# A change to a kernel

A Trainium2 kernel in raw Bass. Each change is traced through the code before it is run; then its result is given, and at the end why.

## The inputs

From the reference program:

~~~python
D_MODEL = 1024
BATCH = 1
SEQ = 512
DEPTH = 1
DEC_BATCH = 8
DEC_SEQ = 1
PAST_LEN = 4096
PAGE_SIZE = 128
HG_HEADS = 8
HG_FDIM = 64
HG_IDIM = 64
HG_W = HG_HEADS * HG_FDIM
HG_IW = HG_HEADS * HG_IDIM
RET_HEADS = 4
RET_DK = 128
RET_DV = 128
RET_QW = RET_HEADS * RET_DK
RET_VW = RET_HEADS * RET_DV
D_FF = 2816
CONV_W = 3
PLE_DIM = 256
CHUNK = 64
ROPE_BASE = 10000.0
EPS = 1e-6
IN_SPLITS = (HG_W, HG_W, HG_IW, HG_IW, RET_QW, RET_QW, RET_VW, RET_VW, D_MODEL, D_MODEL)
IN_COLS = 2 * HG_W + 2 * HG_IW + 2 * RET_QW + 2 * RET_VW + 2 * D_MODEL
kernel_name = 'hybrid_hgrn2_retention_convffn_step'
_drawn_inputs = setup_inputs
def setup_inputs(seed: int = 0) -> dict:
    key = jax.random.key(seed)
    ks = jax.random.split(key, 24)
    def nrm(k, shape, scale):
        return jax.random.normal(k, shape, jnp.float32) * scale
    def gain(k, shape):
        return 1.0 + 0.05 * jax.random.normal(k, shape, jnp.float32)
    return {
        'x_prompt': nrm(ks[0], (BATCH, SEQ, D_MODEL), 1.0),
        'x_sample': nrm(ks[1], (DEC_BATCH, DEC_SEQ, D_MODEL), 1.0),
        'state_hgrn': nrm(ks[2], (DEPTH, DEC_BATCH, HG_HEADS, HG_FDIM, HG_IDIM), 0.5),
        'state_ret': nrm(ks[3], (DEPTH, DEC_BATCH, RET_HEADS, RET_DK, RET_DV), 1.0),
        'state_conv': nrm(ks[4], (DEPTH, DEC_BATCH, CONV_W - 1, D_FF), 1.0),
        'p_prompt': nrm(ks[5], (DEPTH, BATCH, SEQ, PLE_DIM), 1.0),
        'p_sample': nrm(ks[6], (DEPTH, DEC_BATCH, DEC_SEQ, PLE_DIM), 1.0),
        'lb_logits': nrm(ks[7], (DEPTH + 1, HG_W), 0.5),
        'w_in': nrm(ks[8], (DEPTH, D_MODEL, IN_COLS), D_MODEL ** -0.5),
        'g_mix': gain(ks[9], (DEPTH, D_MODEL)),
        'g_hg_out': gain(ks[10], (DEPTH, HG_IW)),
        'g_ret_out': gain(ks[11], (DEPTH, RET_VW)),
        'w_br_hg': nrm(ks[12], (DEPTH, HG_IW, D_MODEL), HG_IW ** -0.5),
        'w_br_ret': nrm(ks[13], (DEPTH, RET_VW, D_MODEL), RET_VW ** -0.5),
        'w_out': nrm(ks[14], (DEPTH, D_MODEL, D_MODEL), D_MODEL ** -0.5),
        'g_ffn': gain(ks[15], (DEPTH, D_MODEL)),
        'w_up': nrm(ks[16], (DEPTH, D_MODEL, 2 * D_FF), D_MODEL ** -0.5),
        'conv_w': nrm(ks[17], (DEPTH, CONV_W, D_FF), CONV_W ** -0.5),
        'conv_b': nrm(ks[18], (DEPTH, D_FF), 0.01),
        'w_down': nrm(ks[19], (DEPTH, D_FF, D_MODEL), D_FF ** -0.5),
        'g_ple': gain(ks[20], (DEPTH, D_MODEL)),
        'w_ple': nrm(ks[21], (DEPTH, PLE_DIM, D_MODEL), PLE_DIM ** -0.5),
        'w_ple_gate': nrm(ks[22], (DEPTH, D_MODEL, D_MODEL), D_MODEL ** -0.5),
        'g_final': gain(ks[23], (D_MODEL,)),
    }
def setup_inputs(seed=0):
    import zlib
    import numpy as np
    out = dict(_drawn_inputs(seed))
    spreads = {}
    factors = {'g_hg_out': 3.11, 'g_ret_out': 3.579, 'conv_b': 8.0, 'g_ple': 26.488}
    for name, (base, spread) in spreads.items():
        noise = np.random.default_rng([zlib.crc32(name.encode()), seed]).standard_normal(out[name].shape)
        drawn = base * np.exp(spread * noise) if base else spread * noise
        out[name] = __import__('jax').numpy.asarray(drawn.astype(out[name].dtype))
    for name, factor in factors.items():
        out[name] = (out[name] * factor).astype(out[name].dtype)
    return out
~~~

## The kernel

This version passes the check below. Parts that the changes do not touch are left out, as marked.

~~~python
import concourse.bass as bass
from concourse import mybir
from contextlib import ExitStack
NT = 512
NS = 8
TT = NT + NS
HT = TT // 2
DM = 1024
DC = DM // 128
CH = 128
NCH = NT // CH
LV = 7
# ... lines 13 to 16 left out
WMAX = FC // 2 * 128
# ... lines 18 to 25 left out
    def __init__(self, eng, sem, after=None):
        self.eng, self.sem, self.base, self.k, self.it, self.per = eng, sem, 0, 0, 0, 0
        self.after = after
    def loop(self, it, per):
        self.base, self.k, self.it, self.per = self.base + self.k, 0, it, per
    def end(self, rounds):
        assert self.k == self.per, (self.k, self.per)
        self.base, self.k, self.it, self.per = self.base + rounds * self.per, 0, 0, 0
# ... lines 34 to 39 left out
def hybrid_layer(nc, x_prompt, x_sample, state_hgrn, state_ret, state_conv, p_prompt, p_sample,
# ... lines 41 to 44 left out
    fp, fr, u32 = mybir.dt.float32, mybir.dt.float32r, mybir.dt.uint32
    ALU, ACT = mybir.AluOpType, mybir.ActivationFunctionType
    MUL, ADD, SUB = ALU.mult, ALU.add, ALU.subtract
# ... lines 48 to 50 left out
    win_v, wbh_v, wbr_v, wout_v = tiles(w_in), tiles(w_br_hg), tiles(w_br_ret), tiles(w_out)
    wup_v, wdn_v, wpl_v, wpg_v = tiles(w_up), tiles(w_down), tiles(w_ple), tiles(w_ple_gate)
    COL = {n: i for n, i in zip(("hq", "hf", "hi", "hg", "rq", "rk", "rv", "rg"), range(0, 32, 4))}
    COL.update(ga=32, gb=40)
# ... lines 55 to 57 left out
    def at(name, shape, off, dt=fp):
        size = 4
        for n in shape[1:]:
            size *= n
        assert off + size <= 212832, (name, off + size)
        return nc.alloc_sbuf_tensor_at(name, shape, dt, offset=base + off)
# ... lines 64 to 75 left out
    raw = [r(f"raw{i}", [128, WMAX]) for i in range(2)]
    whi = [r(f"whi{i}", [128, WMAX], fr) for i in range(2)]
    wlo = [r(f"wlo{i}", [128, WMAX], fr) for i in range(2)]
# ... lines 79 to 84 left out
    ones128 = r("ones128", [128, 128])
    ones1024 = r("ones1024", [128, 128])
    vc = r("vc", [128, 136])
    lbt = r("lbt", [128, 6, 4])
    eps = r("eps", [128, 1])
    ssx = r("ssx", [128, 8])
    ot = r("ot", [128, 512])
    ident = cst[:, offs["ident"]:offs["ident"] + 128]
# ... lines 93 to 102 left out
    xah = r("xah", [128, DC, TT], fr)
    xal = r("xal", [128, DC, TT], fr)
# ... lines 105 to 120 left out
    AR0 = r.at
# ... lines 122 to 144 left out
    r = Region(T0, r.at)
# ... lines 146 to 150 left out
    ktk = at("ktk", [128, 512], r.at)
    sgf = r("sgf", [128, TT])
    rst = r("rst", [128, 4, 128])
    ss = at("ss", [128, 8, 64], r.at)
    zq = [at(f"zq{i}", [128, 4, 2, CH // 2], o)
          for i, o in enumerate((T0 + 10400, r.at + 2048, r.at - 2048, T0 + 3 * TT * 4))]
    rsm = r("rsm", [128, 8, 128])
# ... lines 158 to 168 stand in the diff
    ahl = at("ahl", [128, 4, TT], G0, fr)
    arh = at("arh", [128, 4, TT], G0 + 8 * TT * 4, fr)
    arl = at("arl", [128, 4, TT], AG0, fr)
    A0, B0, H0 = 49152, 49152 + 91520, 49152 + 91520 + 33280
    r = Region(A0, B0)
# ... lines 174 to 176 left out
    xbh = r("xbh", [128, DC, TT], fr)
    xbl = r("xbl", [128, DC, TT], fr)
    r = Region(H0, 212832)
    hT = r("hT", [128, DC, TT])
# ... lines 181 to 202 left out
    yT = r("yT", [128, DC, TT])
    ytok = r("ytok", [128, 5, DM])
    rt = r("rt", [128, 5])
    ctx = ExitStack()
    with ctx:
        def sem(name):
            return ctx.enter_context(nc.semaphore(name))
        acc = [ctx.enter_context(nc.psum_tensor(f"acc{i}", [128, 2, 512], fp)) for i in range(2)]
        lvb = ctx.enter_context(nc.psum_tensor("lvb", [128, 2, 512], fp))
        ob = ctx.enter_context(nc.psum_tensor("ob", [128, 512], fp))
        mb = ctx.enter_context(nc.psum_tensor("mb", [128, 512], fp))
# ... lines 214 to 219 stand in the diff
        lv_full = sem("lv_full")
        zq_ready = sem("zq_ready")
        sc_full = sem("sc_full")
        merged = sem("merged")
        lv_free = [sem(f"lv_free{i}") for i in range(2)]
        misc_full = sem("misc_full")
        misc_free = sem("misc_free")
        ident_loaded = sem("ident_loaded")
        const_loaded = sem("const_loaded")
        vec_loaded = sem("vec_loaded")
        x_loaded = [sem(f"x_loaded{i}") for i in range(5)]
        set_up = sem("set_up")
# ... lines 232 to 241 stand in the diff
        lb_exp = sem("lb_exp")
        xt_stored = sem("xt_stored")
        sig_ready = sem("sig_ready")
        f_done = sem("f_done")
        swapped = sem("swapped")
# ... lines 247 to 305 left out
        def unit(sec, k, it):
            return it * 4 + (SEC[sec][0] + k)
        def parts(sec, k, it, per=4):
            return it * per + (SEC[sec][1] + k)
        def tidx(sec, k, it, per=4):
            return it * (per // 2) + (SEC[sec][2] + k) // 2
        def two(ap):
            return ap.rearrange("p (a b) -> p a b", a=2)
        def ps2(t, lo=0, hi=128):
            return acc[t % 2][lo:hi, :, 0:HT]
        def m4(ap):
# ... lines 317 to 324 stand in the diff
            xp = x_prompt[0].rearrange("(i p) n -> p i n", p=128)
            sp.dma_start(xtok[0:NS, 4, :], x_sample[:, 0, :]).then_inc(x_loaded[4], 16)
            for i in range(NCH):
                sp.dma_start(xtok[:, i, :], xp[:, i, :]).then_inc(x_loaded[i], 16)
            for src, b, row in ((g_mix[0], 0, 8), (lb_logits, 0, 0), (g_ffn[0], 0, 16), (g_ple[0], 0, 24),
                                (g_final, 0, 32), (g_hg_out[0], 0, 40), (g_ret_out[0], 0, 44),
                                (conv_w[0], 1, 0), (conv_b[0], 1, 66)):
                rows = src.rearrange("(c p) -> c p", p=128) if len(src.shape) == 1 \
                    else src.rearrange("i (c p) -> (i c) p", p=128)
                sp.dma_start(vrow[row:row + rows.shape[0], b, :], rows).then_inc(vec_loaded, 16)
            def load(sec, k, it, srcs):
                u = unit(sec, k, it)
                sp.wait_ge(lo_ready, u + 1)
                if len(srcs) == 1:
                    n = (srcs[0].shape[1] + 1) // 2
                    srcs = [srcs[0][:, 0:n], srcs[0][:, n:]]
                at0 = 0
                for src in srcs:
                    n = src.shape[1]
                    dst = raw[k % 2][:, at0 * 128:(at0 + n) * 128].rearrange("p (c n) -> p c n", n=128)
                    sp.dma_start(dst, src).then_inc(raw_loaded[k % 2], 16)
                    at0 += n
            for sec, names in (("A", ("hq", "hf")), ("V", ("hi", "hg"))):
# ... lines 348 to 355 stand in the diff
                for k, n in enumerate(("rq", "rk", "rv", "rg")):
                    load("B", k, it, [win_v[:, :, it + COL[n], :]])
            with sp.Fori(0, 4) as it:
                for k in range(4):
                    load("C", k, it, [win_v[:, :, it * 2 + (COL["ga" if k % 2 == 0 else "gb"] + k // 2), :]])
            with sp.Fori(0, 2) as it:
                for k in range(4):
                    load("D", k, it, [wbh_v[:, :, it * 4 + k, :], wbr_v[:, :, it * 4 + k, :]])
            sp.wait_ge(h_loaded, 16)
            sp.dma_start(ptok[:, 0:NCH, :], p_prompt[0, 0].rearrange("(i p) n -> p i n", p=128)).then_inc(p_loaded, 16)
            sp.dma_start(ptok[0:NS, 4, :], p_sample[0, :, 0, :]).then_inc(p_loaded, 16)
            sp.dma_start(conv_sample[0, :, 0, :], state_conv[0, :, 1, :]).then_inc(stored, 16)
            with sp.Fori(0, 2) as it:
# ... lines 369 to 376 left out
            for it in range(2):
                for k in range(4):
                    load("H", k, it, [wpg_v[:, :, it * 4 + k, :], wpl_v[:, :, it * 4 + k, :]])
                if it == 0:
                    for b in range(2):
                        sp.wait_ge(lv_free[b], L_H // 2)
                    sp.dma_start(conv_prompt[0, 0], csr[0:2, :]).then_inc(stored, 16)
                    sp.dma_start(conv_sample[0, :, 1, :], csr[2:10, :]).then_inc(stored, 16)
            yp = y_prompt[0].rearrange("(i p) n -> p i n", p=128)
            for i in range(5):
                for b in range(2):
                    sp.wait_ge(y_scaled[b], i + 1)
                if i < NCH:
                    sp.dma_start(yp[:, i, :], ytok[:, i, :]).then_inc(stored, 16)
                else:
                    sp.dma_start(y_sample[:, 0, :], ytok[0:NS, 4, :]).then_inc(stored, 16)
            sp.wait_ge(xt_stored, 16)
            sp.wait_ge(ss_stored, 80)
            sp.wait_ge(rsm_stored, 80)
            sp.wait_ge(stored, 16 * 11)
        @block.tensor
        def _(pe):
            def taken():
                pe.sem_inc(pe_passed, 1)
            def level(n):
                return lvb[:, n % 2, :]
            def wait_level(base, k, it, per):
                pe.wait_ge(lv_free[k % 2], it * (per // 2) + (base + k) // 2)
            def wait_misc(base, k, it, per):
                pe.wait_ge(misc_free, it * per + (base + k))
            def product(sec, k, it, slot, tile, chunks, w0, xh, xl, first=True, last=True, tper=4,
                        wait_unit=True, chunk_wait=None, into=None):
                if wait_unit:
                    pe.wait_ge(hi_ready, unit(sec, k, it) + 1)
                    pe.wait_ge(lo_ready, unit(sec, k, it) + 3)
                if first and into is None:
                    pe.wait_ge(acc_free[tile % 2], tidx(sec, tile, it, tper))
                sums = acc[tile % 2] if into is None else into
                n = len(chunks)
                for i, c in enumerate(chunks):
                    if chunk_wait:
                        chunk_wait(c)
                    w = slice((w0 + i) * 128, (w0 + i + 1) * 128)
                    for q, (wt, xx) in enumerate(((whi, xh), (whi, xl), (wlo, xh))):
                        for b in range(2):
                            mm = pe.matmul(sums[:, b, 0:HT], wt[slot][:, w],
                                           xx[:, c, b * HT:(b + 1) * HT],
                                           start=first and i == 0 and q == 0,
                                           stop=last and i == n - 1 and q == 2)
                if last or len(chunks) == FC // 2:
                    mm.then_inc(part_done, 1)
# ... lines 428 to 490 stand in the diff
                    mm = pe.transpose(lvb[:, 0, i * 128:(i + 1) * 128], hiT[:, i * 128:(i + 1) * 128], ident)
                mm.then_inc(v_full, 1)
                pe.transpose(lvb[0:NS, 1, 0:128], hiT[:, NT:TT], ident).then_inc(v_full, 1)
            for it in range(2):
                for k in range(4):
                    if it == 0 and k == 0:
                        def columns_split(c):
                            if c == 4:
                                pe.wait_ge(lo_ready, 3)
# ... lines 500 to 516 stand in the diff
                    if k % 2:
                        pe.wait_ge(acc_free[0], tidx("V", k - 1, it) + 1)
                        pe.wait_ge(v_taken, it * 4 + k)
                        v_transposes()
            def scores(use, it):
                levels = [l for l in (2 * use, 2 * use + 1) if l < LV]
# ... lines 523 to 525 left out
                if use == 3:
                    for c in range(4):
                        for r in range(2):
                            rows = slice(64 * r, 64 * r + 64)
# ... lines 530 to 541 left out
            def halves(k, it, between):
                product("B", k, it, k % 2, k, range(4), 0, xah, xal, last=False)
                between()
                product("B", k, it, k % 2, k, range(4, 8), 4, xah, xal, first=False, wait_unit=False)
            with pe.Fori(0, 4) as it:
# ... lines 547 to 557 left out
                mm.then_inc(misc_full, 1)
# ... lines 559 to 573 left out
                mm.then_inc(misc_full, 1)
                def head_squares():
                    pe.wait_ge(sq_ready, it + 1)
                    wait_misc(M_B, 2, it, 4)
                    pe.matmul(mb[:], blk64, sq[:], start=True, stop=True).then_inc(misc_full, 1)
# ... lines 579 to 589 left out
                mm.then_inc(misc_full, 1)
# ... lines 591 to 651 left out
            with pe.Fori(0, 2) as it:
                for k in range(4):
                    product("E", k, it, k % 2, k, C8, 0, xah, xal,
                            chunk_wait=(lambda c: pe.wait_ge(mix_lo, c + 2)) if k == 0 else None)
# ... lines 656 to 675 left out
            def half_sum(k, it):
                if k < 2:
                    pe.wait_ge(ac_lo, FC // (2 - k) + 1)
                product("G", k, it, k % 2, k // 2, range(11 * (k % 2), 11 * (k % 2) + 11), 0, ach, acl,
                        first=k % 2 == 0, last=k % 2 == 1, tper=2)
# ... lines 681 to 694 left out
            def wait_bank(n):
                pe.wait_ge(lv_free[n % 2], L_Y // 2 + n // 2)
            def y_tile(j, n):
# ... lines 698 to 703 left out
                mm.then_inc(lv_full, 1)
            for j in range(DC):
# ... lines 706 to 711 left out
                if j == 1:
                    for b in range(2):
                        pe.wait_ge(lv_free[b], L_Y // 2)
                product("H", k, it, k % 2, 2 * k, C8, 0, xbh, xbl, tper=8,
                        chunk_wait=wait_tile if j == 0 else None, into=lvb if j == 1 else None)
                product("H", k, it, k % 2, 2 * k + 1, range(2), 8, pxh, pxl, tper=8, wait_unit=False)
# ... lines 718 to 734 left out
            token_sums(tg, True).then_inc(misc_full, 1)
            y_tile(7, 7)
        @block.scalar
        def _(act):
            step = Steps(act, act_s)
            act.sem_inc(ss_stored, 16)
            act.sem_inc(rsm_stored, 16)
            def taken():
                act.sem_inc(act_passed, 1)
            def hi(sec, k, it, size=None):
                act.wait_ge(raw_loaded[k % 2], it * 64 + 32 * ((SEC[sec][0] + k) // 2 + 1))
                n = size or SIZE[sec]
                act.activation(whi[k % 2][:, 0:n], raw[k % 2][:, 0:n], ACT.Copy).then_inc(hi_ready, 1)
            def done(sec, k, it, per=4):
                act.wait_ge(part_done, parts(sec, k, it, per) + 1)
            def ahead(sec, k, it, nxt=None):
                if k < 2:
                    hi(sec, k + 2, it)
                elif nxt is None:
                    hi(sec, k - 2, it + 1)
                else:
                    hi(nxt, k - 2, 0)
            act.dma_start(cst[:, 0:offs["cos"]], consts[:, 0:offs["cos"]]).then_inc(ident_loaded, 16)
            act.wait_ge(set_up, 4)
            act.activation(ssx[:, 5:6], eps[:], ACT.Sqrt)
# ... lines 760 to 779 stand in the diff
            act.sem_inc(v_taken, 1)
            for it in range(2):
                for k in range(4):
                    done("A", k, it)
                    ahead("A", k, it, "V" if it else None)
# ... lines 785 to 791 left out
            def branch_hi(t, it, n):
                act.wait_ge(a_done, it + (n + 1))
                taken()
                act.activation(chunk(t, it), m4(ot[:]), ACT.Copy).then_inc(ah_hi, 1)
            def pad_queries(l, it):
# ... lines 797 to 801 left out
                for p in range(2):
                    rows = slice(64 * p, 64 * p + 64)
                    src = lq[l % 4][rows].rearrange("k c (b two h) -> k c b two h", two=2, h=hb)[:, :, :, 1, :]
                    dst = zq[l % 4][rows, :, p, :].rearrange("k c (b h) -> k c b h", h=hb)
                    ins = act.activation(dst, src, ACT.Copy)
                ins.then_inc(zq_ready, 1)
            for it in range(2):
                for k in range(4):
                    done("V", k, it)
                    ahead("V", k, it)
                    if k % 2 == 0:
                        act.wait_ge(v_full, it * 4 + (k + 1))
                        act.activation(two(hiT[:]), ps2(0), ACT.Copy).then_inc(acc_free[0], 1)
                    else:
# ... lines 816 to 818 left out
                        cols = slice(it * 256 + 128 * (k // 2), it * 256 + 128 * (k // 2) + 128)
                        act.activation(vhg[:, :, cols], m4(lvb[:, 0, :]), ACT.Copy).then_inc(v_taken, 1)
                        act.wait_ge(v_full, it * 4 + (k + 2))
                        taken()
                        act.activation(v8h[:, cols], lvb[0:NS, 1, 0:128], ACT.Copy).then_inc(v_taken, 1)
# ... lines 824 to 827 left out
            act.activation(ones128r[:], ones128[:], ACT.Copy).then_inc(sums_ready, 1)
            act.wait_ge(v_taken, 9)
            act.dma_start(vs_dram[0], v8h[:]).then_inc(vs_stored, 16)
            def hgrn_chunk(it, last=False):
                act.wait_ge(misc_full, it * 4 + (M_B - 2))
                taken()
                act.activation(vst[:], vhg[:, it, :], ACT.Copy).then_inc(vst_ready, 1)
                act.wait_ge(ss_stored, it * 16 + 16)
                act.wait_ge(misc_full, it * 4 + M_B)
# ... lines 837 to 840 left out
                for k, scale in ((0, 1.0), (1, KSCALE)):
# ... lines 842 to 847 left out
                    if k == 0:
                        act.wait_ge(vs_stored, 16)
                        for h2 in range(2):
                            v = vs_dram[0, :, bass.ds(it * 128 + 64 * h2, 64)]
                            act.dma_start(vb[64 * h2:64 * h2 + 64, 0:512].rearrange("k (b v) -> k b v", b=NS),
                                          v.unsqueeze(0).broadcast_to([64, NS, 64])).then_inc(vb_loaded, 16)
# ... lines 854 to 969 left out
            def ffn(it, nxt=None, first=False):
                for k in range(4):
# ... lines 972 to 977 left out
                    if k % 2 == 0:
# ... lines 979 to 981 left out
                        act.activation(cv[:, 0:NT], ab[k // 2][:, 0:NT], ACT.Identity,
                                       scale=vc[:, bass.ds(it * 2 + (48 + k // 2), 1)],
                                       bias=vc[:, bass.ds(it * 2 + (48 + 3 * FC + k // 2), 1)]).then_inc(c_first, 1)
# ... lines 985 to 989 left out
                    else:
                        act.wait_ge(act_ready, it * 2 + (k // 2 + 2))
                        taken()
                        act.activation(ach[:, it * 2 + k // 2, :], gg[:], ACT.Copy).then_inc(ac_hi, 1)
# ... lines 994 to 997 left out
            def down(it, nxt=None):
                for k in range(4):
# ... lines 1000 to 1003 left out
                    if nxt and k < 3:
                        w = min(512, FF - 2 * k * 512)
                        act.wait_ge(lv_full, L_S + 2 * k + 1)
                        act.activation(csr[:, 2 * k * 512:2 * k * 512 + w], lvb[0:10, 0, 0:w],
                                       ACT.Copy).then_inc(lv_free[0], 1)
# ... lines 1009 to 1013 left out
            def y_copy(j, n):
                act.wait_ge(lv_full, L_Y + n + 1)
                act.activation(ytok[:, 0:NCH, j * 128:(j + 1) * 128], m4(lvb[:, 0, :]), ACT.Copy)\
                    .then_inc(lv_free[0], 1)
            for j in range(DC):
# ... lines 1019 to 1031 left out
                act.activation(yT[:, j, :], hT[:, j, :], ACT.Copy, scale=vc[:, 32 + j:33 + j]).then_inc(y_ready, 1)
# ... lines 1033 to 1036 left out
            act.wait_ge(misc_full, M_G + 1)
            act.activation(rt[:, 0:4], mb[:, 0:4], ACT.Sqrt, bias=eps[:])
            act.activation(rt[0:NS, 4:5], mb[0:NS, 4:5], ACT.Sqrt, bias=eps[0:NS]).then_inc(misc_free, 1)
            act.wait_ge(rt_ready, 1)
            act.wait_ge(lv_free[1], L_Y // 2 + 3)
            act.wait_ge(ys_taken, 1)
            for i in range(5):
                n = 128 if i < 4 else NS
                act.activation(ytok[0:n, i, 0:YSPLIT], ytok[0:n, i, 0:YSPLIT], ACT.Copy,
                               scale=rt[0:n, i:i + 1]).then_inc(y_scaled[0], 1)
        @block.vector
        def _(dve):
            def taken():
# ... lines 1050 to 1055 stand in the diff
                dve.wait_ge(hi_ready, unit(sec, k, it) + 1)
                n = SIZE[sec]
                dve.tensor_tensor(wlo[k % 2][:, 0:n], raw[k % 2][:, 0:n], whi[k % 2][:, 0:n].bitcast(fp),
                                  SUB).then_inc(lo_ready, 1)
            def done(sec, k, it, per=4):
                dve.wait_ge(part_done, parts(sec, k, it, per) + 1)
            def ahead(sec, k, it, nxt=None):
                if k < 2:
                    lo(sec, k + 2, it)
                elif nxt is None:
                    lo(sec, k - 2, it + 1)
# ... lines 1067 to 1120 stand in the diff
            step(dve.tensor_tensor(lbt[:, 3, :], lbt[:, 1, :], lbt[:, 5, :], MUL))
            step(dve.tensor_scalar(lbt[:, 4, :], lbt[:, 3, :], -1.0, 1.0, MUL, ADD))
# ... lines 1123 to 1128 stand in the diff
                    j = it * 2 + k // 2
                    if k % 2 == 0:
                        dve.wait_ge(sig_ready, it * 2 + (k // 2 + 1))
                        dve.tensor_tensor(two(qT[:, j, :]), ps2(0), two(sg[k // 2][:]), MUL).then_inc(acc_free[0], 1)
                    else:
                        dve.wait_ge(acc_free[1], tidx("A", k, it) + 1)
                        dve.tensor_scalar(fT[:, j, :], sgf[:], lbt[:, 4, bass.ds(it * 2 + k // 2, 1)],
                                          lbt[:, 3, bass.ds(it * 2 + k // 2, 1)], MUL, ADD).then_inc(f_done, 1)
            with dve.Fori(0, 2) as it:
                for k in range(4):
                    done("V", k, it)
                    ahead("V", k, it)
# ... lines 1141 to 1148 left out
            def merge(use, it):
                for n in (2 * use, 2 * use + 1):
# ... lines 1151 to 1153 left out
                    if n == LV:
                        dve.copy_predicated(
                            sfull[:], ident.bitcast(u32).unsqueeze(1).broadcast_to([128, 8, CH]),
                            lvb[:, 1, 0:8].unsqueeze(2).broadcast_to([128, 8, CH])).then_inc(merged, 1)
                        continue
                    hb = 1 << n
                    dst = sfull[:].rearrange("s e (b two h) -> s e b two h", two=2, h=hb)
                    on = msk[:, n * 64:(n + 1) * 64].rearrange("s (b h) -> s b h", h=hb).unsqueeze(1)\
                        .broadcast_to([128, 8, 64 // hb, hb])
                    src = lvb[:, n % 2, :].rearrange("s (e b h) -> s e b h", e=8, h=hb)
                    dve.copy_predicated(dst[:, :, :, 1, :], on, src).then_inc(merged, 1)
            def rotate(dst, k, it):
                step(dve.tensor_tensor(xs[k][:], xs[k][:], sinT, MUL))
                dve.wait_ge(acc_free[k], tidx("B", k, it) + 1)
                dve.tensor_tensor(dst, dst, xs[k][:], ADD).then_inc(rot_done, 1)
            def chunk(t, c):
                return t[:, :, bass.ds(c * CH, CH)]
            def gate_outputs(gate, it, n, per=1):
                step(dve.reciprocal(rs[:], rs[:]))
                dve.wait_ge(ah_lo, it * per + (n + 1))
                dve.tensor_tensor(ot[:], ob[:], rs[:], MUL).then_inc(o_free, 1)
                dve.wait_ge(o_free, it + (n + 2))
                dve.tensor_tensor(m4(ot[:]), m4(ot[:]), chunk(gate, it), MUL).then_inc(a_done, 1)
            def branch_lo(t_lo, t_hi, it, n):
                dve.wait_ge(ah_hi, it + (n + 1))
                dve.tensor_tensor(chunk(t_lo, it), m4(ot[:]), chunk(t_hi, it).bitcast(fp), SUB).then_inc(ah_lo, 1)
# ... lines 1180 to 1235 left out
            with dve.Fori(0, 4) as it:
# ... lines 1237 to 1264 left out
                cols = qT[:, it, NT:TT], qr[:, it, NT:TT]
# ... lines 1266 to 1338 left out
            def ffn(it, nxt=None, first=False):
                for k in range(4):
# ... lines 1341 to 1361 left out
                    else:
# ... lines 1363 to 1366 left out
                        dve.tensor_tensor(acl[:, j, :], gg[:], ach[:, j, :].bitcast(fp), SUB).then_inc(ac_lo, 1)
# ... lines 1368 to 1373 left out
            def down(it, nxt=None):
                for k in range(4):
# ... lines 1376 to 1381 left out
                    if nxt and k < 3:
                        n = 2 * k + 1
                        w = min(512, FF - n * 512)
                        dve.wait_ge(lv_full, L_S + n + 1)
                        dve.tensor_copy(csr[:, n * 512:n * 512 + w], lvb[0:10, 1, 0:w]).then_inc(lv_free[1], 1)
# ... lines 1387 to 1390 left out
            def y_copy(j, n):
                dve.wait_ge(lv_full, L_Y + n + 1)
                dve.tensor_copy(ytok[:, 0:NCH, j * 128:(j + 1) * 128], m4(lvb[:, 1, :])).then_inc(lv_free[1], 1)
            for j in range(DC):
# ... lines 1395 to 1410 left out
                if j == 4:
                    dve.tensor_copy(ytok[0:NS, 4, 0:512], ob[0:NS, :]).then_inc(ys_taken, 1)
            dve.wait_ge(h_new, DC + 1)
            dve.tensor_tensor(tg[:], hT[:, DC - 1, :], hT[:, DC - 1, :], MUL).then_inc(sq_last, 1)
            dve.wait_ge(misc_free, M_G + 1)
            dve.reciprocal(rt[:, 0:4], rt[:, 0:4])
            dve.reciprocal(rt[0:NS, 4:5], rt[0:NS, 4:5]).then_inc(rt_ready, 1)
            dve.wait_ge(rt_ready, 1)
            dve.wait_ge(lv_free[0], L_Y // 2 + 4)
            dve.wait_ge(lv_full, L_Y + 8)
            for i in range(5):
                n = 128 if i < 4 else NS
                if i < 4:
                    last, from_sbuf = lvb[:, 1, i * 128:(i + 1) * 128], 896
                else:
                    last, from_sbuf = ob[0:NS, :], 512
                dve.tensor_scalar(ytok[0:n, i, YSPLIT:from_sbuf], ytok[0:n, i, YSPLIT:from_sbuf], rt[0:n, i:i + 1],
                                  None, MUL)
                dve.tensor_scalar(ytok[0:n, i, from_sbuf:], last, rt[0:n, i:i + 1], None, MUL).then_inc(y_scaled[1], 1)
        @block.gpsimd
        def _(pool):
            def taken():
                pool.sem_inc(pool_passed, 1)
            step = Steps(pool, pool_s, taken)
            for first in (act_ready, ssq_ready):
# ... lines 1436 to 1441 stand in the diff
            def first_level(c):
                step(pool.tensor_tensor(lk[0][:], one[:].unsqueeze(2).broadcast_to([128, 4, CH]), chunk(fT, c), SUB))
                pool.tensor_tensor(lq[0][:], chunk(qT, c), chunk(fT, c), MUL)
                pool.tensor_tensor(qk[:], chunk(qT, c), lk[0][:], MUL).then_inc(prep, 1)
            def next_level(l, c=None):
# ... lines 1447 to 1464 left out
            def outer(k, w, n):
                pool.wait_ge(vb_loaded, n)
                v = vb[:, 0:NS * w].rearrange("k (b v) -> k b v", b=NS)
                pool.tensor_tensor(v, v, k.unsqueeze(2).broadcast_to([128, NS, w]), MUL).then_inc(outer_ready, 1)
# ... lines 1469 to 1478 left out
            def hgrn(it, last=False):
# ... lines 1480 to 1484 left out
                pool.wait_ge(misc_free, it * 4 + M_B)
                taken()
                pool.tensor_tensor(qz[:], qT[:, it, NT:TT].unsqueeze(1).broadcast_to([128, 2, NS]),
                                   headsel.unsqueeze(2).broadcast_to([128, 2, NS]), MUL).then_inc(smp_staged, 1)
# ... lines 1489 to 1509 left out
            with pool.Fori(0, 4) as it:
                pool.wait_ge(misc_free, it * 4 + M_C)
# ... lines 1512 to 1558 left out
def shape_tables():
# ... lines 1560 to 1579 left out
    offs, at = {}, 0
# ... lines 1581 to 1613 left out
~~~

## The check

Each version is built for the chip and then run in the instruction-level simulator with its race detector on. The run must end, and the outputs must be finite and agree with the reference within bounds. A version can fail by a data race, a semaphore race, a deadlock, NaN or inf, wrong values, a read of memory that it has not written, or a refusal by the build. The simulator fills memory that was never written with NaN and refuses most reads of bytes that still belong to an earlier tile.

## Change 1, to the kernel above

~~~diff
--- before.py
+++ after.py
@@ -158,11 +158,14 @@
     sqh = r("sqh", [128, 512], fr)
     r = Region(G0, 212832)
     xtok = at("xtok", [128, 5, DM], G1)
-    xnr = r("xnr", [128, 5, DM])
+    xnr = r("xnr", [128, DM])
+    xn = r("xn", [128, DC, NT])
     dg = r("dg", [NS, NS])
     vrow = r("vrow", [128, 2, 128])
     xstg = at("xstg", [128, DC, TT], AR0)
     xsm = at("xsm", [128, DC, NS], AR0 + 16640 + 2048)
+    rbt = at("rbt", [128, NCH, 128], AR0 + 16640 + 2048 + 256)
+    bcs = at("bcs", [128, NCH, 128], AR0 + 16640 + 2048 + 256 + 2048)
     gab = at("gab", [128, 2 * DC, TT], G1)
     assert G1 + 16 * TT * 4 <= AG0
     ahh = at("ahh", [128, 4, TT], G0 + 4 * TT * 4, fr)
@@ -214,6 +217,7 @@
         raw_loaded = [sem(f"raw_loaded{i}") for i in range(2)]
         hi_ready = sem("hi_ready")
         lo_ready = sem("lo_ready")
+        hi_half = sem("hi_half")
         lo_half = sem("lo_half")
         part_done = sem("part_done")
         acc_free = [sem(f"acc_free{i}") for i in range(2)]
@@ -232,10 +236,15 @@
         x_sq = sem("x_sq")
         x_root = sem("x_root")
         x_scale = sem("x_scale")
+        x_raw = sem("x_raw")
+        x_copied = [sem(f"x_copied{i}") for i in range(2)]
+        x_rows = sem("x_rows")
+        x_spread = sem("x_spread")
+        spread_copied = sem("spread_copied")
+        x_first = sem("x_first")
         x_norm = sem("x_norm")
         xs_ready = sem("xs_ready")
         x_diag = sem("x_diag")
-        x_tile = sem("x_tile")
         xa_hi = sem("xa_hi")
         xa_lo = sem("xa_lo")
         vec_ready = sem("vec_ready")
@@ -317,8 +326,11 @@
             return ap.rearrange("p (a b) -> p a b", a=4)
         def state(h2):
             return sbd[64 * h2:64 * h2 + 64, :, 64 * h2:64 * h2 + 64]
-        def x_bank(j):
-            return (ob[:], acc[1][:, 0, :], acc[1][:, 1, :], lvb[:, 0, :], lvb[:, 1, :], mb[:])[j % 6]
+        def raw_bank(n):
+            return (lvb[:, 0, :], lvb[:, 1, :], acc[1][:, 0, :], acc[1][:, 1, :],
+                    lvb[:, 0, :], lvb[:, 1, :], ob[:], mb[:])[n]
+        def spread_bank(i):
+            return acc[0][:, 0, i * 128:(i + 1) * 128]
         block = ctx.enter_context(nc.Block())
         @block.sync
         def _(sp):
@@ -348,8 +360,8 @@
                 with sp.Fori(0, 2) as it:
                     for k in range(4):
                         load(sec, k, it, [win_v[:, :, it * 2 + (COL[names[k % 2]] + k // 2), :]])
-            for b in range(2):
-                sp.wait_ge(lv_free[b], 4)
+            sp.wait_ge(x_copied[0], 7)
+            sp.wait_ge(x_copied[1], 1)
             sp.wait_ge(misc_free, 1)
             sp.dma_start(xt_dram, xstg[:]).then_inc(xt_stored, 16)
             with sp.Fori(0, 4) as it:
@@ -428,63 +440,50 @@
             C8 = range(DC)
             def keep_busy(n):
                 for _ in range(n):
-                    pe.matmul(acc[0][:, 0, 0:128], ones128[:], ones1024[:], start=True, stop=True)
+                    pe.matmul(acc[0][:, 1, 256:384], ones128[:], ones1024[:], start=True, stop=True)
             pe.wait_ge(set_up, 2)
             keep_busy(5)
             pe.wait_ge(ident_loaded, 16)
             pe.wait_ge(x_loaded[4], 16)
             for j in range(DC):
-                mm = pe.transpose(mb[:, j * 8:j * 8 + 8], xtok[0:NS, 4, j * 128:(j + 1) * 128],
+                mm = pe.transpose(acc[0][:, 1, j * 8:j * 8 + 8], xtok[0:NS, 4, j * 128:(j + 1) * 128],
                                   ident[0:NS, 0:NS])
             mm.then_inc(misc_full, 1)
             keep_busy(1)
             def raw_rows(n):
                 i = n // 2
                 pe.wait_ge(x_loaded[i], 16)
-                pe.wait_ge(lv_free[n % 2], n // 2)
+                if n in (4, 5):
+                    pe.wait_ge(x_copied[n % 2], 1)
                 for q in range(4):
                     j = 4 * (n % 2) + q
-                    mm = pe.transpose(level(n)[:, q * 128:(q + 1) * 128], xtok[:, i, j * 128:(j + 1) * 128], ident)
-                mm.then_inc(lv_full, 1)
-            for n in range(4):
-                raw_rows(n)
-                if n in (1, 2):
-                    keep_busy(1)
+                    mm = pe.transpose(raw_bank(n)[:, q * 128:(q + 1) * 128], xtok[:, i, j * 128:(j + 1) * 128], ident)
+                mm.then_inc(x_raw, 1)
+            def spread(i):
+                pe.wait_ge(x_rows, i + 1)
+                pe.matmul(spread_bank(i), rbt[:, i, :], ident, start=True, stop=True).then_inc(x_spread, 1)
+            raw_rows(0)
+            raw_rows(1)
             pe.wait_ge(x_diag, 1)
-            pe.wait_ge(misc_free, 1)
-            pe.matmul(mb[:, 0:NS], ones1024[0:NS, :], dg[0:NS, 0:NS], start=True, stop=True).then_inc(misc_full, 1)
-            def vectors():
-                pe.wait_ge(vec_loaded, 16 * 9)
-                pe.wait_ge(misc_free, 2)
-                pe.transpose(mb[:, 0:48], vrow[0:48, 0, :], ident[0:48, 0:48])
-                pe.transpose(mb[:, 48:136], vrow[0:88, 1, :], ident[0:88, 0:88]).then_inc(misc_full, 1)
-            def x_columns(i, j):
-                return pe.transpose(x_bank(j)[:, i * 128:(i + 1) * 128], xnr[:, i, j * 128:(j + 1) * 128], ident)
-            for i in range(NCH):
-                if i == 2:
-                    vectors()
-                if i == NCH - 1:
-                    keep_busy(2)
-                pe.wait_ge(x_norm, i + 1)
-                for j in range(5):
-                    if i == 0 and j >= 3:
-                        if j == 4:
-                            keep_busy(2)
-                        pe.wait_ge(lv_free[j - 3], 2)
-                    mm = x_columns(i, j)
-                    if i == NCH - 1:
-                        mm.then_inc(x_tile, 1)
-            pe.wait_ge(misc_free, 3)
-            for i in range(NCH):
-                mm = x_columns(i, 5)
-            mm.then_inc(x_tile, 1)
-            keep_busy(5)
-            def late_columns():
-                for j in range(6, DC):
-                    pe.wait_ge(xa_lo, j - 6 + 2)
-                    for i in range(NCH):
-                        mm = x_columns(i, j)
-                    mm.then_inc(x_tile, 1)
+            pe.matmul(acc[0][:, 1, 64:64 + NS], ones1024[0:NS, :], dg[0:NS, 0:NS],
+                      start=True, stop=True).then_inc(misc_full, 1)
+            spread(0)
+            raw_rows(2)
+            raw_rows(3)
+            keep_busy(2)
+            spread(1)
+            raw_rows(4)
+            raw_rows(5)
+            pe.wait_ge(vec_loaded, 16 * 9)
+            pe.transpose(acc[0][:, 1, 72:120], vrow[0:48, 0, :], ident[0:48, 0:48])
+            pe.transpose(acc[0][:, 1, 120:208], vrow[0:88, 1, :], ident[0:88, 0:88]).then_inc(misc_full, 1)
+            raw_rows(6)
+            raw_rows(7)
+            spread(2)
+            keep_busy(4)
+            spread(3)
+            keep_busy(6)
+            pe.sem_inc(lv_full, 8)
             pe.sem_inc(v_full, 1)
             def v_transposes():
                 for i in range(NCH):
@@ -500,17 +499,12 @@
                             pe.wait_ge(xa_lo, c + 2)
                         pe.wait_ge(hi_ready, 1)
                         pe.wait_ge(lo_half, 1)
-                        product("A", 0, 0, 0, 0, range(2), 0, xah, xal, last=False, wait_unit=False,
-                                chunk_wait=columns_split)
-                        late_columns()
-                        product("A", 0, 0, 0, 0, range(2, DC), 2, xah, xal, first=False, wait_unit=False,
-                                chunk_wait=columns_split)
+                        product("A", 0, 0, 0, 0, C8, 0, xah, xal, wait_unit=False, chunk_wait=columns_split)
                     else:
+                        if it == 0 and k == 1:
+                            pe.wait_ge(x_copied[0], 3)
                         product("A", k, it, k % 2, k, C8, 0, xah, xal)
-                    if it == 0:
-                        raw_rows(k + 4)
-            for b in range(2):
-                pe.wait_ge(lv_free[b], 4)
+            pe.wait_ge(x_copied[0], 7)
             with pe.Fori(0, 2) as it:
                 for k in range(4):
                     product("V", k, it, k % 2, k, C8, 0, xah, xal)
@@ -760,20 +754,32 @@
             for q, i in enumerate((4, 0, 1, 2, 3)):
                 n = 128 if i < 4 else NS
                 act.wait_ge(x_loaded[i], 16)
-                act.activation(xnr[0:n, i, :], xtok[0:n, i, :], ACT.Square,
+                act.activation(xnr[0:n, :], xtok[0:n, i, :], ACT.Square,
                                accum_out=ssx[0:n, i:i + 1]).then_inc(x_sq, 1)
                 act.wait_ge(x_sq, q + 1)
                 act.activation(ssx[0:n, i:i + 1], ssx[0:n, i:i + 1], ACT.Sqrt, bias=eps[0:n],
                                scale=1.0 / DM).then_inc(x_root, 1)
+                if i == 1:
+                    act.wait_ge(x_raw, 2)
+                    act.activation(xstg[:, 4:8, 0:128], m4(raw_bank(1)), ACT.Copy).then_inc(x_copied[1], 1)
+                    act.wait_ge(x_spread, 1)
+                    act.activation(bcs[:, 0, :], spread_bank(0), ACT.Copy).then_inc(spread_copied, 1)
             act.dma_start(cst[:, offs["cos"]:], consts[:, offs["cos"]:]).then_inc(const_loaded, 16)
             act.dma_start(msk[:], masks).then_inc(const_loaded, 16)
-            hi("A", 0, 0)
-            act.wait_ge(xs_ready, 1)
-            act.activation(xah[:, :, NT:TT], xsm[:], ACT.Copy).then_inc(xa_hi, 1)
+            for h in range(2):
+                cols = slice(h * 512, h * 512 + 512)
+                act.wait_ge(raw_loaded[0], 16 * (h + 1))
+                act.activation(whi[0][:, cols], raw[0][:, cols], ACT.Copy).then_inc(hi_ready if h else hi_half, 1)
+            act.wait_ge(x_spread, 4)
+            act.activation(bcs[:, 3, :], spread_bank(3), ACT.Copy).then_inc(spread_copied, 1)
+            act.wait_ge(x_first, 1)
             for j in range(DC):
-                act.wait_ge(x_tile, j + 1)
-                act.activation(xah[:, j, 0:NT], x_bank(j), ACT.Copy,
+                act.wait_ge(x_norm, (4, 4, 5, 5, 7, 7, 7, 7)[j])
+                act.activation(xah[:, j, 0:NT], xn[:, j, :], ACT.Copy,
                                scale=vc[:, 8 + j:9 + j]).then_inc(xa_hi, 1)
+                if j == 0:
+                    act.wait_ge(xs_ready, 1)
+                    act.activation(xah[:, :, NT:TT], xsm[:], ACT.Copy).then_inc(xa_hi, 1)
             hi("A", 1, 0)
             act.wait_ge(vec_ready, 1)
             act.activation(lbt[:, 1:3, :], lbt[:, 1:3, :], ACT.Exp).then_inc(lb_exp, 1)
@@ -1050,6 +1056,8 @@
                 dve.sem_inc(dve_passed, 1)
             step = Steps(dve, dve_s)
             dve.sem_inc(lo_ready, 2)
+            for b in range(2):
+                dve.sem_inc(lv_free[b], 4)
             for first in (*acc_free, rot_done, f_done, merged, o_free, ah_lo, mix_lo, ac_lo, h_new):
                 dve.sem_inc(first, 1)
             def lo(sec, k, it):
@@ -1067,54 +1075,65 @@
                 else:
                     lo(nxt, k - 2, 0)
             dve.wait_ge(misc_full, 1)
-            dve.tensor_copy(xstg[:, :, NT:TT], mb[:, 0:64].rearrange("p (a b) -> p a b", b=NS)).then_inc(misc_free, 1)
+            dve.tensor_copy(xstg[:, :, NT:TT], acc[0][:, 1, 0:64].rearrange("p (a b) -> p a b", b=NS)).then_inc(misc_free, 1)
             def x_copy(n):
-                dve.wait_ge(lv_full, n + 1)
+                dve.wait_ge(x_raw, n + 1)
                 h, i = n % 2, n // 2
-                dve.tensor_copy(xstg[:, 4 * h:4 * h + 4, i * 128:(i + 1) * 128], m4(lvb[:, h, :])).then_inc(lv_free[h], 1)
-            def token_scale(i, q):
-                n = 128 if i < 4 else NS
-                dve.wait_ge(x_root, q + 1)
-                dve.reciprocal(ssx[0:n, i:i + 1], ssx[0:n, i:i + 1]).then_inc(x_scale, 1)
-                dve.wait_ge(x_scale, q + 1)
-                if i < 4:
-                    dve.tensor_scalar(xnr[:, i, :], xtok[:, i, :], ssx[:, i:i + 1], None, MUL).then_inc(x_norm, 1)
-            token_scale(4, 0)
+                dve.tensor_copy(xstg[:, 4 * h:4 * h + 4, i * 128:(i + 1) * 128], m4(raw_bank(n))).then_inc(x_copied[0], 1)
+            def token_rows(i):
+                dve.wait_ge(x_root, i + 2)
+                dve.reciprocal(rbt[:, i, :], ssx[:, i:i + 1].broadcast_to([128, 128])).then_inc(x_rows, 1)
+            def normal(i, n, j0, j1):
+                dve.wait_ge(x_raw, 2 * i + n + 1)
+                dst = xn[:, 4 * n + j0:4 * n + j1, i * 128:(i + 1) * 128]
+                dve.tensor_tensor(dst, raw_bank(2 * i + n)[:, j0 * 128:j1 * 128].rearrange("p (a b) -> p a b", b=128),
+                                  bcs[:, i, :].unsqueeze(1).broadcast_to([128, j1 - j0, 128]),
+                                  MUL).then_inc(x_norm, 1)
+            def low_column(j):
+                dve.wait_ge(xa_hi, j + 1 + (j > 0))
+                dve.scalar_tensor_tensor(xal[:, j, 0:NT], xn[:, j, :], vc[:, 8 + j:9 + j],
+                                         xah[:, j, 0:NT].bitcast(fp), MUL, SUB).then_inc(xa_lo, 1)
+            def spread_copy(i):
+                dve.wait_ge(x_spread, i + 1)
+                dve.tensor_copy(bcs[:, i, :], spread_bank(i)).then_inc(x_scale, 1)
+                dve.wait_ge(x_scale, i + 1)
+            dve.wait_ge(x_root, 1)
+            dve.reciprocal(ssx[0:NS, 4:5], ssx[0:NS, 4:5]).then_inc(x_scale, 1)
+            dve.wait_ge(x_scale, 1)
             dve.tensor_scalar(dg[0:NS, 0:NS], ident[0:NS, 0:NS], ssx[0:NS, 4:5], float(DM), MUL, MUL).then_inc(x_diag, 1)
+            token_rows(0)
             x_copy(0)
-            token_scale(0, 1)
-            x_copy(1)
+            token_rows(1)
+            dve.wait_ge(misc_full, 2)
+            dve.tensor_tensor(xsm[:], acc[0][:, 1, 64:64 + NS].unsqueeze(1).broadcast_to([128, DC, NS]),
+                              xstg[:, :, NT:TT], MUL).then_inc(misc_free, 1)
+            spread_copy(1)
+            normal(1, 0, 0, 4)
             x_copy(2)
-            token_scale(1, 2)
-            x_copy(3)
-            dve.wait_ge(misc_full, 2)
-            dve.tensor_tensor(xsm[:], mb[:, 0:NS].unsqueeze(1).broadcast_to([128, DC, NS]), xstg[:, :, NT:TT],
-                              MUL).then_inc(misc_free, 1)
-            token_scale(2, 3)
-            token_scale(3, 4)
+            token_rows(2)
+            normal(1, 1, 0, 4)
+            spread_copy(2)
+            normal(2, 0, 0, 4)
             dve.wait_ge(misc_full, 3)
-            dve.tensor_copy(vc[:], mb[:, 0:136]).then_inc(misc_free, 1)
+            dve.tensor_copy(vc[:], acc[0][:, 1, 72:208]).then_inc(misc_free, 1)
+            token_rows(3)
             dve.wait_ge(misc_free, 3)
             dve.tensor_tensor(xsm[:], xsm[:], vc[:, 8:16].unsqueeze(2).broadcast_to([128, DC, NS]),
                               MUL).then_inc(xs_ready, 1)
-            def first_lo(h):
-                cols = slice(h * 512, h * 512 + 512)
-                dve.wait_ge(hi_ready, 1)
-                dve.tensor_tensor(wlo[0][:, cols], raw[0][:, cols], whi[0][:, cols].bitcast(fp), SUB)\
-                    .then_inc(lo_ready if h else lo_half, 1)
-            first_lo(0)
-            dve.wait_ge(xa_hi, 1)
+            dve.wait_ge(spread_copied, 2)
+            normal(3, 0, 0, 2)
+            normal(3, 0, 2, 4)
+            low_column(0)
+            dve.wait_ge(xa_hi, 2)
             dve.tensor_tensor(xal[:, :, NT:TT], xsm[:], xah[:, :, NT:TT].bitcast(fp), SUB).then_inc(xa_lo, 1)
-            for j in range(DC):
-                dve.wait_ge(xa_hi, j + 2)
-                dve.scalar_tensor_tensor(xal[:, j, 0:NT], x_bank(j), vc[:, 8 + j:9 + j],
-                                         xah[:, j, 0:NT].bitcast(fp), MUL, SUB).then_inc(xa_lo, 1)
-                if j == 1:
-                    first_lo(1)
+            normal(2, 1, 0, 4)
+            normal(3, 1, 0, 4)
+            for j in range(1, DC):
+                low_column(j)
+            x_copy(3)
             step(dve.tensor_tensor(lbt[:, 0, :], vc[:, 0:4], vc[:, 4:8], ALU.max))
             step(dve.tensor_tensor(lbt[:, 1, :], vc[:, 0:4], lbt[:, 0, :], SUB))
             dve.tensor_tensor(lbt[:, 2, :], vc[:, 4:8], lbt[:, 0, :], SUB).then_inc(vec_ready, 1)
-            lo("A", 1, 0)
             dve.wait_ge(lb_exp, 1)
             step(dve.tensor_tensor(lbt[:, 5, :], lbt[:, 1, :], lbt[:, 2, :], ADD))
             step(dve.reciprocal(lbt[:, 5, :], lbt[:, 5, :]))
@@ -1123,6 +1142,8 @@
             for it in range(2):
                 for k in range(4):
                     done("A", k, it)
+                    if it == 0 and k == 0:
+                        dve.wait_ge(lo_ready, 4)
                     ahead("A", k, it, "V" if it else None)
                     if it == 0:
                         x_copy(k + 4)
@@ -1436,6 +1457,21 @@
                 pool.sem_inc(first, 1)
             for t, v in ((ones128, 1.0 / 128), (ones1024, 1.0 / DM), (eps, EPS), (ssx, 1.0), (sbd, 0.0), (one, 1.0)):
                 pool.memset(t[:], v).then_inc(set_up, 1)
+            pool.wait_ge(x_copied[0], 1)
+            pool.wait_ge(x_copied[1], 1)
+            pool.wait_ge(spread_copied, 1)
+            pool.tensor_tensor(xn[:, :, 0:128], xstg[:, :, 0:128],
+                               bcs[:, 0, :].unsqueeze(1).broadcast_to([128, DC, 128]),
+                               MUL).then_inc(x_first, 1)
+            for h in range(2):
+                cols = slice(h * 512, h * 512 + 512)
+                pool.wait_ge(hi_ready if h else hi_half, 1)
+                pool.tensor_tensor(wlo[0][:, cols], raw[0][:, cols], whi[0][:, cols].bitcast(fp), SUB)\
+                    .then_inc(lo_ready if h else lo_half, 1)
+            pool.wait_ge(hi_ready, 2)
+            pool.wait_ge(lo_ready, 3)
+            pool.tensor_tensor(wlo[1][:, 0:1024], raw[1][:, 0:1024], whi[1][:, 0:1024].bitcast(fp), SUB)\
+                .then_inc(lo_ready, 1)
             pool.wait_ge(const_loaded, 32)
             def chunk(t, c):
                 return t[:, :, bass.ds(c * CH, CH)]
~~~

### Trace

1. The hunks in order.
 - Buffers: `xnr` shrinks to [128, DM]; `xn` [128, DC, NT], `rbt` and `bcs` are new.
 - Semaphores: `hi_half`, `x_raw`, `x_copied[2]`, `x_rows`, `x_spread`, `spread_copied` and `x_first` are added; `x_tile` goes.
 - `raw_bank(n)` maps to lvb0, lvb1, acc1/0, acc1/1, lvb0, lvb1, ob, mb. `spread_bank(i)` is a 128-column slice of acc0/0.
 - SP waits on `x_copied` instead of `lv_free`.
 - PE: keep_busy moves to acc0/1 columns 256:384, the small sums and vectors to acc0/1 columns 0:208. There are eight raw_rows and four spreads, and `lv_full` gets +8.
 - ACT: copies bcs 0 and 3, splits the first `whi` copy in halves, and reads `xn`.
 - DVE: `lv_free` +4 each, row reciprocals, `normal`, `low_column`, and a wait on `lo_ready` 4.
 - Pool: writes xn chunk 0, then `wlo[0]` in halves, then `wlo[1]`.

2. Are the `x_norm` thresholds right? DVE order gives normal(1,0)=1, (1,1)=2, (2,0)=3, (3,0,0:2)=4, (3,0,2:4)=5, (2,1)=6, (3,1)=7. ACT waits `(4, 4, 5, 5, 7, 7, 7, 7)[j]`. For j=0, columns 0 to 3 of chunks 1 and 2 are done by 3, and chunk 3 columns 0, 1 by 4. For j=2, count 5 covers columns 2, 3. For j=4, count 7 covers the upper half. Chunk 0 comes from Pool behind `x_first` 1. All of `xn` is written before it is read.

3. Can DVE and ACT lock up? DVE's low_column(0) waits `xa_hi` 1, which ACT gives after `x_norm` 4, `x_first`, `x_spread` 4 and both halves of raw[0]. Pool's `x_first` needs `x_copied[0]` 1 (DVE x_copy(0)), `x_copied[1]` 1 and `spread_copied` 1 (ACT, at i=1). ACT at i=1 needs `x_spread` 1, fed by token_rows(0), which needs `x_root` 2; ACT signals that at i=0. `xs_ready` precedes low_column(0) on DVE. No cycle.

4. Bank reuse. raw_rows(4) writes lvb0 after `x_copied[0]` 1, which x_copy(0) gives. raw_rows(5) writes lvb1 after ACT's `x_copied[1]` 1. Product A k=1 takes acc1 after `x_copied[0]` 3: x_copy(0), (2), (3). Both `normal(1, ...)` reads precede x_copy(3) on DVE. x_copy(4..7) bring the count to 7, matching SP and PE. Bytes are covered.

5. Does `bcs` have ordered writers? bcs 0 and 3 are ACT's, with `spread_copied` 1 and 2; Pool waits 1, DVE waits 2 before normal(3). bcs 1 and 2 are DVE's own, with `x_scale` 2 and 3 awaited; the reciprocal gave 1. This closes.

6. Counters moved off their old producers. `misc_full` and `misc_free` still reach 3 before section B. `lv_free` receives 4 per bank at DVE start, the number the eight former copies gave; `lv_full` gets 8, as before. `lo_ready` begins at 2, Pool's second half makes 3, Pool's `wlo[1]` makes 4, and DVE waits 4 before its first `ahead`. Pool's increments depend on loads that needed the initial 2, so no mixture exists there.

7. PSUM acc0/1. PE's transposes signal `misc_full` 1, then keep_busy(1) writes columns 256:384 while DVE reads columns 0:64 of the same bank. No wait separates these. Likewise ACT reads spread_bank(0) while PE may issue spread(1) after `x_rows` 2. The bytes are disjoint, yet the Trainium skill's PSUM page says a TensorE write and another engine's access to one bank and quadrant collide even at disjoint columns. This is a real exposure on the chip; whether the check reports disjoint columns is not settled by the printed lines. It stays as a second candidate.

8. The first `whi` copy. The old `hi("A", 0, 0)` waited for `raw_loaded[0]` 32. The new code is
 `act.wait_ge(raw_loaded[0], 16 * (h + 1))`, so 16 for columns 0:512, then 32.
 The producer is `load("A", 0, 0, ...)`. `len(srcs) == 1`, so n = (8+1)//2 = 4 and the source is split into chunks 0:4 and 4:8. Both are sent by `sp.dma_start(dst, src).then_inc(raw_loaded[k % 2], 16)`, back to back. SP has no wait between them; `sp.wait_ge(lo_ready, u + 1)` stands only before the pair.

9. Does value 16 mean that the first half has landed? The Trainium skill's DMA page says a DMA's 16 is made of increments by up to 16 independent engines, that completion is not FIFO per issuing queue, and that with two DMAs in flight on one semaphore a wait for the first can be filled by the second's early increments. With ten engines of DMA 0 and six of DMA 1, the semaphore reads 16 while part of raw[0][:, 0:512] is still arriving. No other wait on ACT in between concerns raw_loaded.

10. Is this pattern closed elsewhere? The remaining `hi` calls wait `it * 64 + 32 * (...)`, the total of a pair, and later pairs on that slot start only after `lo_ready`. `vec_loaded` is awaited at its full 144. The x chunks have one semaphore each. Only the new wait on 16 stops midway through a pair in flight. Pool's first-half subtraction inherits it: it reads raw[0][:, 0:512] behind `hi_half` only.

11. Operands: Pool's new instructions touch SBUF only; `lvb`, `acc`, `ob` and `mb` are read by DVE and ACT. The fp32 transposes and the fp32 `rbt` matmul write PSUM within a bank. The spread product gives rbt transposed against ident, that is row-broadcast scales, as intended. The base AR0 region around `rbt` and `bcs` is left out and not guessed at.

12. Weighing. The wait of step 8 can be met by different increments on any schedule, since both DMAs share the semaphore with nothing between them. The bank sharing of step 7 is earlier in time but disjoint in bytes. The forecast is a semaphore race at `raw_loaded[0]` 16, with a bank conflict as the runner-up.

Verdict before the run: it fails with a semaphore race (chance of passing: 14 in 100).

### Result

The version failed with a data race.

~~~text
PsumBankConflict: PSUM bank conflict (core 0): DVE READ(acc0) and the earlier PE WRITE(acc0) both use PSUM bank 1, partitions 0-31, and nothing orders them: the earlier instruction is PE instruction #14 and engine DVE is only synchronized with PE instructions through #13.
Prior Instruction I-791 :  PE Matmult out=[dt.float32@acc0_set+768:[[1024, 128], [1, 128]]] in=[dt.float32@ones1024_59_set:[[128, 128], [1, 128]], dt.float32@ones128_58_set:[[128, 128], [1, 128]]] start_tensor_calc=True stop_tensor_calc=True tile_size=(128, 128) tile_position=(0, 0) 
Current Instruction I-5580 : DVE TensorCopy wait:S[misc_full]>=1 out=[dt.float32@xstg_132_set+512:[[4160, 128], [520, 8], [1, 8]]] in=[dt.float32@acc0_set+512:[[1024, 128], [1, 64]]]  update:S[misc_free]++1
~~~

## Trying a fix

Step 7: I-791, PE #14, is `keep_busy(1)`; I-5580 is the `xstg` copy, synchronized through #13. Unordered likewise: `keep_busy(2)` and the vector transposes against `xsm`, `keep_busy(4)` against `vc`, `spread(1)` against ACT. Waits on existing counts suffice; step 9's `raw_loaded[0]` needs 32.

~~~diff
--- before.py
+++ after.py
@@ -450,4 +450,5 @@
                                   ident[0:NS, 0:NS])
             mm.then_inc(misc_full, 1)
+            pe.wait_ge(misc_free, 1)
             keep_busy(1)
             def raw_rows(n):
@@ -462,4 +463,6 @@
             def spread(i):
                 pe.wait_ge(x_rows, i + 1)
+                if i == 1:
+                    pe.wait_ge(spread_copied, 1)
                 pe.matmul(spread_bank(i), rbt[:, i, :], ident, start=True, stop=True).then_inc(x_spread, 1)
             raw_rows(0)
@@ -471,4 +474,5 @@
             raw_rows(2)
             raw_rows(3)
+            pe.wait_ge(misc_free, 2)
             keep_busy(2)
             spread(1)
@@ -481,4 +485,5 @@
             raw_rows(7)
             spread(2)
+            pe.wait_ge(misc_free, 3)
             keep_busy(4)
             spread(3)
@@ -769,5 +774,5 @@
             for h in range(2):
                 cols = slice(h * 512, h * 512 + 512)
-                act.wait_ge(raw_loaded[0], 16 * (h + 1))
+                act.wait_ge(raw_loaded[0], 32)
                 act.activation(whi[0][:, cols], raw[0][:, cols], ACT.Copy).then_inc(hi_ready if h else hi_half, 1)
             act.wait_ge(x_spread, 4)
~~~

Each PE write into the two `acc0` banks now follows the last read there: `x_rows` 3 and 4 already order `spread(2)` and `spread(3)` behind the DVE copies. No wait closes a cycle, since DVE reaches each `misc_free` count with data PE has already signalled, and ACT needs only `x_raw` 2 and `x_spread` 1. No count changes. The remaining risk is a conflict over `rbt` and `bcs`, whose neighbours are left out. Chance of passing: 77 in 100.

The patched version passed the check.

The run confirms that with the five edits no bank conflict or other fault is reported; no edit was tested alone, so the wait for 32 is not proven by the run, and the patched version was not run on a chip. The patch orders the accesses, so it cures the fault. It gives up starting the first `whi` copy on half a load, and holds `raw_rows(0)` behind DVE's copy; early fillers in `mb`, idle until `raw_rows(7)`, would avoid the latter, but that variant was not run.

## Why change 1 failed

The rule is that two engines on one PSUM bank and quadrant must be ordered, whatever the columns. It comes from the message and from the Trainium skill's PSUM page, which measures errors and wrong reads on trn2 even at disjoint columns; a chip is exposed to harm whenever the two overlap. Before the change the small results went through `mb` and keep_busy wrote acc0's bank 0, so the filler never shared a bank with DVE's copies.

The trace in hindsight. Step 7 found the exact pair, cited the page that decides it, and then left it open: "whether the check reports disjoint columns is not settled". The result files a PSUM bank conflict under data race, and the page works by bank and quadrant. Step 12 then ranked it second, although it comes earlier and is unordered; "on any schedule" fits the missing order of the two DMAs' increments, but a read of bytes that have not landed needs the second DMA's increments to arrive early.

Step 6 checked only totals of `misc_free` and missed that PE's old waits for 1, 2 and 3 were gone. Without the third, `keep_busy(4)` is unordered with DVE's read of columns 72:208, since `spread(2)` before it waits only for `x_rows` 3, which DVE gives before that read.

The fault of steps 8 to 10 stands in the code and by the DMA page, though no run reported it. The patched version does not have it: ACT waits for 32, the total of the pair, before either half. Step 7's `spread(1)` exposure is gone too, through `spread_copied` 1.

To carry over. When a change puts accesses of two engines into one PSUM bank, compare them by bank and quadrant, not by column. Check that each write there is either ordered before the read, for example by coming no later than the matmul or transpose whose increment the reader awaits, or is itself ordered behind the read, for example by a wait for the increment that the read gives, and that two engines' reads there are ordered too.
